# A change to a kernel

A Trainium2 kernel in Tile for eight cores. Each change is traced through the code before it is run; then its result is given, and at the end why.

## The inputs

From the reference program:

~~~python
D_MODEL = 1024
BATCH = 1
SEQ = 2048
DEPTH = 1
CHUNK = 64
SB_BLOCK = 128
PLE_DIM = 256
MIX_WIDTH = D_MODEL
SB_WIDTH = MIX_WIDTH // 2
ML_WIDTH = MIX_WIDTH - SB_WIDTH
SB_HEADS = 8
SB_HEAD_DIM = SB_WIDTH // SB_HEADS
ML_HEADS = 4
ML_HEAD_DIM = ML_WIDTH // ML_HEADS
CONV_K = 4
EPS = 1e-6
SPLIT_SIZES = (SB_WIDTH, SB_WIDTH, SB_WIDTH, SB_WIDTH, ML_WIDTH, ML_WIDTH, ML_WIDTH, ML_WIDTH, ML_WIDTH, ML_HEADS, ML_HEADS)
N_IN = 4 * SB_WIDTH + 5 * ML_WIDTH + 2 * ML_HEADS
kernel_name = 'hybrid_stickbreaking_mlstm_block'
_drawn_inputs = setup_float32
def setup_float32(seed: int = 0) -> dict:
    key = jax.random.key(0)
    ks = jax.random.split(key, 15)
    nrm = jax.random.normal
    f32 = jnp.float32
    return {
        'x': nrm(ks[0], (BATCH, SEQ, D_MODEL), f32),
        'p': nrm(ks[1], (DEPTH, BATCH, SEQ, PLE_DIM), f32),
        'pre_norm_w': 1.0 + 0.05 * nrm(ks[2], (DEPTH, D_MODEL), f32),
        'w_in': nrm(ks[3], (DEPTH, D_MODEL, N_IN), f32) * D_MODEL ** -0.5,
        'ml_conv_w': nrm(ks[4], (DEPTH, CONV_K, 2 * ML_WIDTH), f32) * CONV_K ** -0.5,
        'ml_conv_b': 0.02 * nrm(ks[5], (DEPTH, 2 * ML_WIDTH), f32),
        'ml_i_bias': 0.1 * nrm(ks[6], (DEPTH, ML_HEADS), f32),
        'ml_f_bias': jnp.linspace(3.0, 6.0, ML_HEADS, dtype=f32)[None, :] + 0.01 * nrm(ks[7], (DEPTH, ML_HEADS), f32),
        'sb_norm_w': 1.0 + 0.05 * nrm(ks[8], (DEPTH, SB_WIDTH), f32),
        'ml_norm_w': 1.0 + 0.05 * nrm(ks[9], (DEPTH, ML_WIDTH), f32),
        'w_out': nrm(ks[10], (DEPTH, MIX_WIDTH, D_MODEL), f32) * MIX_WIDTH ** -0.5,
        'post_norm_w': 1.0 + 0.05 * nrm(ks[11], (DEPTH, D_MODEL), f32),
        'ple_w_up': nrm(ks[12], (DEPTH, PLE_DIM, D_MODEL), f32) * PLE_DIM ** -0.5,
        'ple_w_gate': nrm(ks[13], (DEPTH, D_MODEL, D_MODEL), f32) * D_MODEL ** -0.5,
        'ple_b_gate': 0.02 * nrm(ks[14], (DEPTH, D_MODEL), f32),
    }
def setup_float32(seed=0):
    import zlib
    import numpy as np
    out = dict(_drawn_inputs(seed))
    spreads = {}
    factors = {'ml_conv_b': 5.754, 'ml_i_bias': 64.0, 'ple_b_gate': 22.889}
    for name, (base, spread) in spreads.items():
        noise = np.random.default_rng([zlib.crc32(name.encode()), seed]).standard_normal(out[name].shape)
        drawn = base * np.exp(spread * noise) if base else spread * noise
        out[name] = __import__('jax').numpy.asarray(drawn.astype(out[name].dtype))
    for name, factor in factors.items():
        out[name] = (out[name] * factor).astype(out[name].dtype)
    return out
def setup_inputs():
    return {k: jnp.asarray(v).astype(jnp.bfloat16) for k, v in setup_float32(0).items()}
~~~

## The kernel

This version passes the check below. Parts that the changes do not touch are left out, as marked.

~~~python
import math
from contextlib import ExitStack
import concourse.bass as bass
from concourse import mybir
from concourse.libnrt import PhysicalAddress, get_dma_mask_from_physical, logical_to_physical_core_id
AF = mybir.ActivationFunctionType
ALU = mybir.AluOpType
AX = mybir.AxisListType
F32 = mybir.dt.float32
BF = mybir.dt.bfloat16
FH = mybir.dt.float16
EPS = 1e-6
GROUPS = [list(range(8))]
NOSYNC = mybir.DependencyInfo(mybir.DependencyClass.NoSync, mybir.DependencyReason.DATA)
def input_shard_spec():
    return {}
class ActOrder:
    SETS = {AF.Tanh: 0, AF.Exp: 0, AF.Softplus: 1}
    def __init__(self, tc):
        self.tc, self.nc = tc, tc.nc
        self.prev, self.cur, self.which = [], [], None
    def __call__(self, out, in_, func, **kw):
        inst = self.nc.scalar.activation(out, in_, func, **kw)
        s = self.SETS.get(func)
        if s is None:
            return inst
        if s != self.which:
            self.prev, self.cur, self.which = self.cur, [], s
        for p in self.prev:
            self.tc.add_manual_dep(inst.ins, p.ins.name, NOSYNC, reason="act table order")
        self.cur.append(inst)
        return inst
def kernel(tc, ins, outs):
# ... lines 34 to 37 left out
    with ExitStack() as st:
        con = st.enter_context(tc.sbuf_pool(name="con", bufs=1))
        big = st.enter_context(tc.sbuf_pool(name="big", bufs=2))
        sb = st.enter_context(tc.sbuf_pool(name="sb", bufs=2))
        pj = st.enter_context(tc.psum_pool(name="pj", bufs=2))
        pz = st.enter_context(tc.psum_pool(name="pz", bufs=3))
        po_ = st.enter_context(tc.psum_pool(name="po", bufs=1))
        pm = st.enter_context(tc.psum_pool(name="pm", bufs=2))
        def bank(name):
            return pm.tile([128, 512], F32, tag="pm", name=name)
        def tbank(name):
            return pm.tile([128, 8, 128], BF, tag="pm", name=name)
        ENG = mybir.EngineType
        sched = tc.manual_schedule(engines={ENG.SP, ENG.Activation, ENG.DVE, ENG.Pool, ENG.PE})
        sched.__enter__()
        xt = {}
        fin = [con.tile([128, 1024], BF, name=f"fin{c}") for c in range(2)]
        def load_x(key, row):
            t = sb.tile([128, 1024], BF, tag="xt", bufs=4, name="xt")
            d = nc.sync.dma_start(out=t[:], in_=x[row, :])
            xt[key] = t
            return d
# ... lines 60 to 66 left out
        prew = con.tile([128, 8], BF, name="prew")
        with nc.allow_non_contiguous_dma(reason="small per-channel vector"):
            nc.scalar.dma_start(out=prew[:], in_=ins["pre_norm_w"][0].rearrange("(k p) -> p k", p=128))
        wqk = con.tile([128, 8, 128], BF, name="wqk")
        wml = con.tile([128, 8, 128], BF, name="wml")
        wt = con.tile([128, 8, 322], BF, name="wt")
        wif = con.tile([128, 8, 5], BF, name="wif")
        def wsl(dst, off, n):
            nc.sync.dma_start(out=dst, in_=w_in[:, bass.ds(off, n)].rearrange("(k p) c -> p k c", p=128))
# ... lines 76 to 85 left out
        convw = con.tile([128, 4], BF, name="convw")
        convb = con.tile([128, 1], BF, name="convb")
        ifb = con.tile([128, 2], BF, name="ifb")
# ... lines 89 to 95 left out
        warm = con.tile([128, 1], F32, name="warm")
        nc.vector.memset(warm[:], 0.0)
        act(warm[:], warm[:], AF.Tanh)
        mhalf = con.tile([128, 4], F32, name="mhalf")
        nc.vector.memset(mhalf[:], -0.5)
        idb = con.tile([128, 128], BF, name="idb")
        idf = con.tile([128, 128], F32, name="idf")
# ... lines 103 to 105 left out
        def rsqrt(ssq, n, w, tag="", bufs=2):
            p = ssq.shape[0]
            ms = sb.tile([p, w], F32, tag=f"ms{w}{tag}", name="ms", bufs=bufs)
            nc.vector.tensor_scalar(ms[:], ssq, 1.0 / n, EPS, op0=ALU.mult, op1=ALU.add)
            r = sb.tile([p, w], F32, tag=f"rs{w}{tag}", name="rs", bufs=bufs)
            nc.gpsimd.tensor_tensor(r[:], ms[:], mhalf[0:p, 0:w], ALU.pow)
            return r
        xL = [big.tile([128, 8, 512], BF, tag="xl", bufs=2, name=f"xL{e}") for e in range(2)]
        xG = big.tile([128, 8, 8, 128], BF, tag="xg", bufs=1, name="xG")
        def norm_a(t):
            junk = sb.tile([128, 1024], BF, tag="junk", bufs=1, name="junk")
            ssq = sb.tile([128, 1], F32, tag="ssq", bufs=3, name="ssq")
            act(junk[:], t[:], AF.Square, accum_out=ssq[:])
            return t, rsqrt(ssq[:], 1024, 1, "x", 3)
        def norm_b(tr):
            t, r = tr
            u = sb.tile([128, 1024], BF, tag="r1k", bufs=2, name="u")
            nc.vector.tensor_scalar(u[:], t[:], r[:], None, op0=ALU.mult)
            tp = tbank("tp")
            for k in range(8):
                nc.tensor.transpose(tp[:, k, :], u[:, 128 * k : 128 * k + 128], idb[:])
            return tp
        def warm_pe(n):
            for _ in range(n):
                w = pz.tile([128, 512], F32, tag="z", name="w")
                nc.tensor.matmul(w[:], fin[1][:, 0:128], fin[1][:, 0:512], start=True, stop=True)
        def norm_c(tp, dst):
            nc.vector.tensor_copy(dst, tp[:])
        def fold(w, n):
            for k in range(8):
                nc.vector.tensor_scalar(w[:, k, 0:n], w[:, k, 0:n], prewf[:, k : k + 1], None, op0=ALU.mult)
        qk = con.tile([128, 2048], BF, name="qk")
        dup = con.tile([128, 2048], BF, name="dup")
        mlT = con.tile([128, 2, 2048], BF, name="mlT")
        tok = con.tile([128, 16, 322], BF, name="tok")
        gif = con.tile([128, 2, 16], F32, name="gif")
        gz = con.tile([128, 16, 128], BF, name="gz")
        go = con.tile([128, 16, 64], BF, name="go")
        cT = con.tile([128, 16], F32, name="cT")
        eg = con.tile([128, 4, 16], F32, name="eg")
        DT = con.tile([128, 16, 128], BF, name="DT")
        msgS = [con.tile([128, 8, 64], BF, name=f"msgS{c}") for c in range(2)]
        rcvS = [con.tile([128, 8, 64], BF, name=f"rcvS{c}") for c in range(2)]
        msgM = [con.tile([128, 8, 33], F32, name=f"msgM{c}") for c in range(2)]
        rcvM = [con.tile([128, 8, 33], F32, name=f"rcvM{c}") for c in range(2)]
        def bf_view(m):
            return m[:].rearrange("p r f -> p (r f)").bitcast(BF).rearrange("p (r f) -> p r f", r=8)
        C32 = con.tile([128, 65], F32, name="C32")
        m0 = con.tile([1, 1], F32, name="m0")
        evac = {}
        def x_rhs(p, k):
            return xL[p // 3][:, k, :] if p in (0, 3) else xG[:, 4 * (p - 1) : 4 * p, k, :]
        def x_lhs(p, q, k):
            return xL[p // 3][:, k, 128 * q : 128 * q + 128] if p in (0, 3) else xG[:, 4 * (p - 1) + q, k, :]
        def tokens(p):
            for q in range(4):
                i = 4 * p + q
                ps = pj.tile([128, 512], F32, tag="pj", name="ps")
                for k in range(8):
                    nc.tensor.matmul(ps[:, 0:322], x_lhs(p, q, k), wt[:, k, :], start=(k == 0), stop=(k == 7))
                    if k == 3:
                        yield
                evac["t", i] = nc.vector.tensor_copy(tok[:, i, 0:320], ps[:, 0:320])
                nc.vector.tensor_tensor(gif[:, :, i], ps[:, 320:322], ifb[:], ALU.add)
                yield
        mine = sb.tile([128, 8, 128], BF, tag="t8", bufs=2, name="mine")
        aa, bb_ = {}, {}
        prewf = con.tile([128, 8], F32, name="prewf")
        tiles = [(xt[t], xL[0][:, :, 128 * t : 128 * t + 128]) for t in range(4)] + [(xt["own"], mine[:])]
        warm_pe(11)
        for step in range(7):
# ... lines 177 to 185 left out
        warm_pe(2)
        nc.vector.tensor_tensor(wt[:, :, 320:322], wif[:, :, 0:5:4], prewf[:].unsqueeze(2).to_broadcast([128, 8, 2]), ALU.mult)
        fold(wt, 320)
        tk0 = tokens(0)
        for _ in range(4):
            next(tk0)
        fold(wqk, 128)
        sched.__exit__(None, None, None)
        fold(wml, 128)
        with tc.collective(replica_groups=GROUPS, shared_outs=[xG[:]], sems=1) as cc:
            inc = cc.remote_dma_broadcast_einops(
                xG[:].rearrange("p r k t -> p r (k t)"), mine[:].rearrange("p k t -> p (k t)"),
                remote_sem=cc.sems[0], repeat="R p f -> S p R f")
            cc.wait_inc(cc.sems[0], inc, acquire=[xG[:]])
        def norm_T(t, dst):
            norm_c(norm_b(norm_a(t)), dst)
        mneg4 = con.tile([128, 4, 128], BF, name="mneg4")
        nc.gpsimd.memset(mneg4[:], 0.0)
        nc.gpsimd.affine_select(out=mneg4[:], in_=mneg4[:], pattern=[[0, 4], [1, 128]], compare_op=ALU.is_ge, fill=-30000.0, base=0, channel_multiplier=-1)
        mstr = con.tile([128, 128], BF, name="mstr")
        nc.gpsimd.memset(mstr[:], 0.0)
        nc.gpsimd.affine_select(out=mstr[:], in_=mstr[:], pattern=[[1, 128]], compare_op=ALU.is_gt, fill=-1e9, base=0, channel_multiplier=-1)
        all8 = con.tile([128, 128], FH, name="all8")
        nc.gpsimd.memset(all8[:], -8.0)
        tri8 = con.tile([128, 128], FH, name="tri8")
        nc.gpsimd.affine_select(out=tri8[:], in_=all8[:], pattern=[[-1, 128]], compare_op=ALU.is_ge, fill=0.0, base=0, channel_multiplier=1)
        sel = con.tile([96, 8], BF, name="sel")
        nc.gpsimd.memset(sel[:], 0.0)
        for g in range(3):
            nc.gpsimd.affine_select(out=sel[:], in_=sel[:], pattern=[[-1, 8]], compare_op=ALU.not_equal, fill=1.0, base=-32 * g, channel_multiplier=1)
        ones8 = con.tile([8, 128], F32, name="ones8")
        nc.vector.memset(ones8[:], 1.0)
        ones1b = con.tile([1, 128], BF, name="ones1b")
        nc.vector.memset(ones1b[:], 1.0)
        LNS = math.log(128 ** -0.5 / 4.0)
        xres = [con.tile([128, 1024], BF, name=f"xres{c}") for c in range(2)]
        ptok = [con.tile([128, 256], BF, name=f"ptok{c}") for c in range(2)]
        nwb = con.tile([128, 1024], BF, name="nwb")
        postw = con.tile([128, 1024], BF, name="postw")
        bg = con.tile([1, 1024], BF, name="bg")
        wu = con.tile([128, 2, 1024], BF, name="wu")
        SYNC = mybir.DependencyInfo(mybir.DependencyClass.Sync, mybir.DependencyReason.DATA)
        def late_loads():
            ds = []
            for c in range(2):
                ds.append(nc.sync.dma_start(out=xres[c][:], in_=x[bass.ds(c * 1024 + pid * 128, 128), :]))
                ds.append(nc.sync.dma_start(out=ptok[c][:], in_=ins["p"][0, 0][bass.ds(c * 1024 + pid * 128, 128), :]))
            ds.append(nc.sync.dma_start(out=wu[:], in_=ins["ple_w_up"][0].rearrange("(k p) c -> p k c", p=128)))
            for e, nm in enumerate(("sb_norm_w", "ml_norm_w")):
                ds.append(nc.sync.dma_start(out=nwb[:, 512 * e : 512 * e + 512], in_=ins[nm][0:1, :].to_broadcast([128, 512])))
            ds.append(nc.sync.dma_start(out=postw[:], in_=ins["post_norm_w"][0:1, :].to_broadcast([128, 1024])))
            ds.append(nc.sync.dma_start(out=bg[:], in_=ins["ple_b_gate"][0:1, :]))
        nc.gpsimd.memset(tok[:, :, 320:321], 1.0)
        nc.gpsimd.memset(C32[:], 0.0)
        nc.gpsimd.memset(m0[:], 0.0)
        rawprev = [None]
        copies = []
        def behind_copies(d):
            for c in copies:
                tc.add_manual_dep(d.ins, c.ins.name, NOSYNC, reason="queue order")
        def sb_features(p):
            ts_ = slice(512 * p, 512 * p + 512)
            ps = pj.tile([128, 512], F32, tag="pj", name="ps")
            for k in range(8):
                nc.tensor.matmul(ps[:], wqk[:, k, :], x_rhs(p, k), start=(k == 0), stop=(k == 7))
                if k == 3:
                    yield
            evac[p] = nc.scalar.copy(qk[:, ts_], ps[:])
            nc.sync.dma_start(out=dup[0:64, ts_], in_=qk[64:128, ts_])
            nc.sync.dma_start(out=dup[64:128, ts_], in_=qk[0:64, ts_])
            yield
        def ml_features(p):
            ts_ = slice(512 * p, 512 * p + 512)
            ps = pj.tile([128, 512], F32, tag="pj", name="ps")
            for k in range(8):
                nc.tensor.matmul(ps[:], wml[:, k, :], x_rhs(p, k), start=(k == 0), stop=(k == 7))
                if k == 3:
                    yield
            raw = sb.tile([128, 515], BF, tag="raw", name="raw")
            if p == 0:
                nc.gpsimd.memset(raw[:, 0:3], 0.0)
            else:
                nc.vector.tensor_copy(raw[:, 0:3], rawprev[0][:, 512:515])
            rawprev[0] = raw
            nc.scalar.copy(raw[:, 3:515], ps[:])
            acc = sb.tile([128, 512], F32, tag="acc", name="acc")
            nc.vector.tensor_scalar(acc[:], raw[:, 0:512], convw[:, 0:1], convb[:], op0=ALU.mult, op1=ALU.add)
            for j in range(1, 4):
                nc.vector.scalar_tensor_tensor(acc[:], raw[:, j : j + 512], convw[:, j : j + 1], acc[:], op0=ALU.mult, op1=ALU.add)
            accs[p] = acc
            yield
        accs = {}
        def ml_finish(p):
            ts_ = slice(512 * p, 512 * p + 512)
            acc = accs[p]
            sg = sb.tile([128, 512], BF, tag="sg", name="sg")
            act(sg[:], acc[:], AF.Tanh, scale=0.5)
            mlm = sb.tile([128, 512], BF, tag="mlm", name="mlm", bufs=1)
            nc.vector.scalar_tensor_tensor(mlm[:], sg[:], 1.0, acc[:], op0=ALU.add, op1=ALU.mult)
            gat = sb.tile([128, 8, 512], BF, tag="gat", name="gat")
            with tc.collective(replica_groups=GROUPS, shared_outs=[gat[:]], sems=1) as cc:
                inc = cc.remote_dma_broadcast_einops(gat[:], mlm[:], remote_sem=cc.sems[0], repeat="R p f -> S p R f")
                cc.wait_inc(cc.sems[0], inc, acquire=[gat[:]])
            gats[p] = gat
        gats = {}
        def ml_fetch(p):
            ts_, gat = slice(512 * p, 512 * p + 512), gats[p]
            copies.append(nc.sync.dma_start(out=mlT[:, :, ts_], in_=gat[:, bass.ds(head * 2, 2), :]))
        def tokens_act(p):
            g4 = slice(4 * p, 4 * p + 4)
            th = sb.tile([128, 4, 192], BF, tag="th", name="th")
            act(th[:], tok[:, g4, 64:256], AF.Tanh, scale=0.5)
            nc.gpsimd.tensor_scalar(go[:, g4, :], th[:, :, 0:64], 1.0, None, op0=ALU.add)
            nc.vector.scalar_tensor_tensor(gz[:, g4, :], th[:, :, 64:192], 1.0, tok[:, g4, 128:256], op0=ALU.add, op1=ALU.mult)
        def gates_pre(h):
            i8 = slice(8 * h, 8 * h + 8)
            tp = bank("tp")
            for g in range(2):
                nc.tensor.transpose(tp[0:8, 128 * g : 128 * g + 128], gif[:, g, i8], idf[:])
            sp = sb.tile([8, 128], F32, tag="sp8", name="sp", bufs=1)
            act(sp[:], tp[0:8, 128:256], AF.Softplus, scale=-1.0)
            ig = sb.tile([8, 128], F32, tag="ig", name="ig", bufs=1)
            nc.vector.tensor_copy(ig[:], tp[0:8, 0:128])
            return sp, ig
        def gates(h, sp, ig):
            i8 = slice(8 * h, 8 * h + 8)
            nB = sb.tile([8, 128], F32, tag="nB", name="nB", bufs=1)
            nc.vector.tensor_tensor_scan(nB[:], ones8[:], sp[:], 0.0, op0=ALU.mult, op1=ALU.add)
            trio = sb.tile([8, 3, 128], F32, tag="trio", name="trio", bufs=1)
            c = trio[:, 0, :]
            nc.vector.tensor_add(c, ig[:], nB[:])
            Mx = sb.tile([8, 128], F32, tag="Mx", name="Mx", bufs=1)
            nc.vector.tensor_tensor_scan(Mx[:], c, c, -1e30, op0=ALU.max, op1=ALU.max)
            yield
            rp = bank("rp")
            nc.tensor.transpose(rp[0:1, 0:8], Mx[:, 127:128], idf[0:8, 0:8])
            nc.tensor.transpose(rp[0:1, 8:16], nB[:, 127:128], idf[0:8, 0:8])
            yield
            rows = sb.tile([1, 2, 8], F32, tag="rows", name="rows", bufs=1)
            nc.vector.tensor_copy(rows[:].rearrange("p a b -> p (a b)"), rp[0:1, 0:16])
            mrow = sb.tile([1, 9], F32, tag="mrow", name="mrow", bufs=1)
            nc.vector.tensor_copy(mrow[:, 0:1], m0[:])
            nc.vector.tensor_tensor_scan(mrow[:, 1:9], rows[:, 0, :], rows[:, 1, :], m0[:], op0=ALU.max, op1=ALU.subtract)
            mn = sb.tile([1, 16], F32, tag="mn", name="mn", bufs=1)
# ... lines 330 to 336 left out
            mB = sb.tile([128, 17], F32, tag="mB", name="mB", bufs=1)
            nc.vector.tensor_copy(mB[:, 0:16], bp[:, 0:16])
            nc.vector.tensor_copy(mB[0:8, 16:17], bp[0:8, 16:17])
            N = trio[:, 1, :]
            nc.vector.tensor_scalar(N, Mx[:], mB[0:8, 16:17], None, op0=ALU.max)
            nc.vector.tensor_sub(trio[:, 2, :], nB[:], N)
            parts = []
            for nm, s0, mul, add in (("pN", N, -1.0, 0.0), ("pc", c, 1.0, LNS)):
                f = sb.tile([8, 128], F32, tag="f" + nm, name="f" + nm, bufs=1)
                nc.vector.tensor_scalar(f[:], s0, mul, add, op0=ALU.mult, op1=ALU.add)
                pp = sb.tile([96, 128], BF, tag=nm, name=nm, bufs=1)
                nc.gpsimd.memset(pp[:], 0.0)
                for g in range(3):
                    nc.vector.tensor_copy(pp[32 * g : 32 * g + 8, :], f[:])
                    if g < 2:
                        nc.vector.tensor_sub(f[:], f[:], pp[32 * g : 32 * g + 8, :])
                parts.append(pp)
            yield
            cp = bank("cp")
            for g in range(3):
                nc.tensor.transpose(cp[:, 8 * g : 8 * g + 8], trio[:, g, :], idf[0:8, 0:8])
            yield
            nc.vector.tensor_scalar(cT[:, i8], cp[:, 0:8], LNS, None, op0=ALU.add)
            ev = sb.tile([128, 4, 8], F32, tag="ev", name="ev", bufs=1)
            nc.vector.tensor_sub(ev[:, 0, :], mB[:, 0:8], cp[:, 8:16])
            nc.vector.tensor_copy(ev[:, 1, :], cp[:, 16:24])
            nc.vector.tensor_sub(ev[:, 2, :], cT[:, i8], mB[:, 8:16])
            nc.vector.tensor_sub(ev[:, 3, :], mB[:, 0:8], mB[:, 8:16])
            act(eg[:, :, i8], ev[:], AF.Exp)
            for g in range(2):
                dp = bank("dp")
                nc.tensor.matmul(dp[:], idb[:], mneg4[:].rearrange("p a b -> p (a b)"), start=True, stop=False)
                for j in range(4):
                    i = 4 * g + j
                    js = slice(128 * j, 128 * j + 128)
                    nc.tensor.matmul(dp[:, js], sel[:, i : i + 1].to_broadcast([96, 128]), parts[0][:], start=False, stop=False)
                    nc.tensor.matmul(dp[:, js], parts[1][:], sel[:, i : i + 1].to_broadcast([96, 128]), start=False, stop=(j == 3))
                act(DT[:, 8 * h + 4 * g : 8 * h + 4 * g + 4, :].rearrange("p a b -> p (a b)"), dp[:], AF.Exp)
                yield
        def ml_group(g, m):
            i4 = slice(4 * g, 4 * g + 4)
            q4 = slice((4 * g) % 8, (4 * g) % 8 + 4)
            t0 = 512 * g
            qT = lambda j: mlT[:, 0, t0 + 128 * j : t0 + 128 * j + 128]
            kT = lambda j: mlT[:, 1, t0 + 128 * j : t0 + 128 * j + 128]
            tp = tbank("tp")
            for j in range(4):
                nc.tensor.transpose(tp[:, j, :], kT(j), idb[:])
            kt = sb.tile([128, 4, 128], BF, tag="kt", name="kt", bufs=1)
            nc.scalar.copy(kt[:], tp[:, 0:4, :])
            yield
            s = bank("s")
            for j in range(4):
                nc.tensor.matmul(s[:, 128 * j : 128 * j + 128], kT(j), qT(j), start=True, stop=True)
            yield
            W = sb.tile([128, 4, 128], BF, tag="W", name="W", bufs=1)
            nc.vector.tensor_mul(W[:].rearrange("p a b -> p (a b)"), s[:], DT[:, i4, :].rearrange("p a b -> p (a b)"))
            vw = sb.tile([128, 4, 65], BF, tag="vw", name="vw", bufs=1)
            nc.gpsimd.tensor_tensor(vw[:], tok[:, i4, 256:321], eg[:, 2, i4].unsqueeze(2).to_broadcast([128, 4, 65]), ALU.mult)
            yield
            cp = bank("cp")
            for j in range(4):
                nc.tensor.matmul(cp[:, 65 * j : 65 * j + 65], kt[:, j, :], vw[:, j, :], start=True, stop=True)
            yield
            Cb = sb.tile([128, 4, 65], BF, tag="Cb", name="Cb", bufs=1)
            for j in range(4):
                i = 4 * g + j
                nc.vector.tensor_copy(Cb[:, j, :], C32[:])
                nc.vector.scalar_tensor_tensor(C32[:], C32[:], eg[:, 3, i : i + 1], cp[:, 65 * j : 65 * j + 65], op0=ALU.mult, op1=ALU.add)
            yield
            ni = bank("ni")
            for j in range(4):
                nc.tensor.matmul(ni[:, 65 * j : 65 * j + 65], qT(j), Cb[:, j, :], start=True, stop=True)
            yield
            num = sb.tile([128, 4, 65], F32, tag="num", name="num", bufs=1)
            v4 = lambda b: b[:, 0:260].rearrange("p (a b) -> p a b", a=4)
            nc.vector.tensor_tensor(num[:], v4(ni), eg[:, 0, i4].unsqueeze(2).to_broadcast([128, 4, 65]), ALU.mult)
            n = bank("n")
            for j in range(4):
                nc.tensor.matmul(n[:, 65 * j : 65 * j + 65], W[:, j, :], tok[:, 4 * g + j, 256:321], start=True, stop=True)
            yield
            nc.vector.tensor_tensor(num[:], num[:], v4(n), ALU.add)
            den = sb.tile([128, 4], F32, tag="den", name="den", bufs=1)
            nc.vector.scalar_tensor_tensor(den[:], num[:, :, 64], -1.0, eg[:, 1, i4], op0=ALU.mult, op1=ALU.max)
            nc.vector.tensor_tensor(den[:], den[:], num[:, :, 64], ALU.max)
            rd = sb.tile([128, 4], F32, tag="rd", name="rd", bufs=1)
            nc.vector.reciprocal(rd[:], den[:])
            hg = sb.tile([128, 4, 64], F32, tag="hg", name="hg", bufs=1)
            nc.vector.tensor_tensor(hg[:], go[:, i4, :], rd[:].unsqueeze(2).to_broadcast([128, 4, 64]), ALU.mult)
            hh = sb.tile([128, 4, 64], F32, tag="hh", name="hh", bufs=1)
            nc.vector.tensor_tensor(hh[:], num[:, :, 0:64], hg[:], ALU.mult)
            nc.vector.tensor_tensor(hg[:], hh[:], hh[:], ALU.mult)
            nc.vector.tensor_reduce(m[:, q4, 32:33], hg[:], AX.X, ALU.add)
            nc.vector.tensor_tensor(bf_view(m)[:, q4, 0:64], hh[:], gz[:, i4, 64:128], ALU.mult)
            yield
        def zpair(s, b, last):
            zs = []
            for bb in (b, b - 1):
                c0 = 128 * max(0, bb - 4 * s)
                z = pz.tile([128, 512], F32, tag="z", name="z")
                if bb >= 4 * s:
                    nc.tensor.matmul(z[:, c0 : c0 + 128], idb[:], mstr[:], start=True, stop=False)
                zs.append((bb, c0, z))
            for e, (bb, c0, z) in enumerate(zs):
                ks = slice(128 * bb, 128 * bb + 128)
                diag = bb >= 4 * s
                for c1, c2 in ((c0 + 128, 512), (c0, c0 + 128)) if diag else ((0, 512),):
                    if c1 == c2:
                        continue
                    qs = slice(512 * s + c1, 512 * s + c2)
                    lh, rh = (dup[0:64, ks], qk[0:64, qs]) if e == 0 else (qk[64:128, ks], dup[64:128, qs])
                    nc.tensor.matmul(z[:, c1:c2], lh, rh, start=not diag, stop=last and c1 in (0, c0))
            return zs
        def sb_keep(s):
            spt = sb.tile([128, 12 + 4 * (s % 2), 512], FH, tag=f"spt{s % 2}", name="spt", bufs=1)
            kept[s] = spt
            nc.gpsimd.memset(spt[:, 4 * s + 3, 256:384], 0.0)
            for b in range(4 * s + 3, 0, -2):
                for bb, c0, z in zpair(s, b, True):
                    act(spt[:, bb, c0:512], z[:, c0:512], AF.Softplus, scale=0.125)
                yield
        def sb_attend(s, m):
            spt = kept[s]
            o = po_.tile([128, 4, 64], F32, tag="o", name="o")
            R = None
            def weigh(todo):
                for bb, c0, aT in todo:
                    for j in range(c0 // 128, 4):
                        nc.tensor.matmul(o[:, j, :], aT[:, 128 * j : 128 * j + 128], tok[:, bb, 0:64], start=(bb == 4 * s + 3), stop=(bb == 0 and j == 3))
            before = []
            for b in range(4 * s + 3, 0, -2):
                now = []
                for bb, c0, z in zpair(s, b, False):
                    r0 = min(512, c0 + 128) if bb >= 4 * s else 0
                    if bb == 4 * s + 2:
                        R = spt[:, bb + 1, :]
                    elif bb < 4 * s + 2:
                        Rn = sb.tile([128, 512], FH, tag="R", bufs=3, name="R")
                        nc.vector.tensor_tensor(Rn[:, r0:512], spt[:, bb + 1, r0:512], R[:, r0:512], ALU.add)
                        if bb >= 4 * s:
                            nc.vector.memset(Rn[:, r0 - 128 : r0], 0.0)
                        R = Rn[:]
                    if bb < 4 * s + 3:
                        nc.tensor.matmul(z[:, r0:512], all8[:], R[:, r0:512], start=False, stop=False)
                    nc.tensor.matmul(z[:, c0:512], tri8[:], spt[:, bb, c0:512], start=False, stop=True)
                    aT = sb.tile([128, 512], BF, tag="aT", bufs=4, name="aT")
                    act(aT[:, c0:512], z[:, c0:512], AF.Exp, scale=0.125)
                    now.append((bb, c0, aT))
                    if bb == b:
                        yield
                weigh(before)
                before = now
                yield
            weigh(before)
            i4 = slice(4 * s, 4 * s + 4)
            q4 = slice((4 * s) % 8, (4 * s) % 8 + 4)
            sq = sb.tile([128, 4, 64], F32, tag="on", name="sq", bufs=1)
            act(sq[:], o[:], AF.Square)
            ssq = sb.tile([128, 4], F32, tag="ssq4", name="ssq", bufs=1)
            nc.vector.tensor_reduce(ssq[:].unsqueeze(2), sq[:], AX.X, ALU.add)
            r = rsqrt(ssq[:], 64, 4, "s")
            on = sb.tile([128, 4, 64], F32, tag="on", name="on", bufs=1)
            nc.vector.tensor_tensor(on[:], o[:], r[:].unsqueeze(2).to_broadcast([128, 4, 64]), ALU.mult)
            nc.vector.tensor_tensor(m[:, q4, :], on[:], gz[:, i4, 0:64], ALU.mult)
            yield
        kept = {}
        def exchange(src, dst):
            with tc.collective(replica_groups=GROUPS, shared_outs=[dst[:]], sems=1) as cc:
                inc = cc.remote_dma_broadcast_einops(dst[:], src[:], remote_sem=cc.sems[0], rearrange="R p S f -> S p R f")
                cc.wait_inc(cc.sems[0], inc, acquire=[dst[:]])
        pT = [con.tile([128, 2, 128], BF, name=f"pT{c}") for c in range(2)]
        def ple_T(c):
            tp = tbank("tp")
            for k in range(2):
                nc.tensor.transpose(tp[:, k, :], ptok[c][:, 128 * k : 128 * k + 128], idb[:])
            nc.vector.tensor_scalar(pT[c][:], tp[:, 0:2, :], 0.5, None, op0=ALU.mult)
        late = {}
        def tail_ml(c):
            wo = late["wom"]
            y = rcvM[c]
            sq = sb.tile([128, 4], F32, tag="sq4", name="sq4")
            yq = y[:].rearrange("p (h two) f -> p h two f", two=2)
            nc.vector.tensor_add(sq[:], yq[:, :, 0, 32], yq[:, :, 1, 32])
            r4 = rsqrt(sq[:], 512, 4, "t")
            yn = sb.tile([128, 4, 128], BF, tag="yn", name="yn", bufs=1)
            for h in range(4):
                nc.vector.scalar_tensor_tensor(
                    yn[:, h, :].rearrange("p (two f) -> p two f", two=2), bf_view(y)[:, 2 * h : 2 * h + 2, 0:64], r4[:, h : h + 1],
                    nwb[:, 512 + 128 * h : 640 + 128 * h].rearrange("p (two f) -> p two f", two=2), op0=ALU.mult, op1=ALU.mult)
            yT = sb.tile([128, 4, 128], BF, tag="yT", name="yT", bufs=1)
            tp = tbank("tp")
            for k in range(4):
                nc.tensor.transpose(tp[:, k, :], yn[:, k, :], idb[:])
            nc.scalar.copy(yT[:], tp[:, 0:4])
            yield
            po = [pj.tile([128, 512], F32, tag="pj", name="po") for _ in range(2)]
            for h in range(2):
                for k in range(4):
                    nc.tensor.matmul(po[h][:], yT[:, k, :], wo[:, k, 512 * h : 512 * h + 512], start=(k == 0), stop=False)
                yield
            pos[c] = po
        pos = {}
        def tail(c):
            po, wo = pos[c], late["wos"]
            yn = sb.tile([128, 512], BF, tag="yn", name="yn", bufs=1)
            nc.vector.tensor_mul(yn[:], rcvS[c][:].rearrange("p r f -> p (r f)"), nwb[:, 0:512])
            yT = sb.tile([128, 4, 128], BF, tag="yT", name="yT", bufs=1)
            tp = tbank("tp")
            for k in range(4):
                nc.tensor.transpose(tp[:, k, :], yn[:, 128 * k : 128 * k + 128], idb[:])
            nc.vector.tensor_copy(yT[:], tp[:, 0:4])
            yield
            ssq = sb.tile([128, 2], F32, tag="ssqo", name="ssqo")
            for h in range(2):
                for k in range(4):
                    nc.tensor.matmul(po[h][:], yT[:, k, :], wo[:, k, 512 * h : 512 * h + 512], start=False, stop=(k == 3))
                junk = sb.tile([128, 1024], BF, tag="junk", bufs=1, name="junk")
                act(junk[:, 0:512], po[h][:], AF.Square, accum_out=ssq[:, h : h + 1])
                yield
            s1 = sb.tile([128, 1], F32, tag="s1", name="s1")
            nc.vector.tensor_add(s1[:], ssq[:, 0:1], ssq[:, 1:2])
            r = rsqrt(s1[:], 1024, 1, "t")
            hfs[c] = hf = [sb.tile([128, 512], F32, tag="xt", bufs=4, name="hf") for _ in range(2)]
            hb = sb.tile([128, 1024], BF, tag="r1k", bufs=2, name="hb")
            hTs[c] = hT = sb.tile([128, 8, 128], BF, tag="t8", bufs=2, name="hT")
            tp = tbank("tp")
            for h in range(2):
                hs = slice(512 * h, 512 * h + 512)
                pn = sb.tile([128, 512], F32, tag="acc", name="pn")
                nc.vector.scalar_tensor_tensor(pn[:], po[h][:], r[:], postw[:, hs], op0=ALU.mult, op1=ALU.mult)
                nc.vector.tensor_add(hb[:, hs], pn[:], xres[c][:, hs])
                nc.gpsimd.tensor_add(hf[h][:], pn[:], xres[c][:, hs])
                for k in range(4):
                    nc.tensor.transpose(tp[:, 4 * h + k, :], hb[:, 512 * h + 128 * k : 512 * h + 128 * k + 128], idb[:])
                nc.scalar.copy(hT[:, 4 * h : 4 * h + 4], tp[:, 4 * h : 4 * h + 4])
                yield
        hfs, hTs = {}, {}
        def tail_gate(c):
            hf, hT = hfs[c], hTs[c]
            for hs in PIECES[c]:
                h, w, lo = hs.start // 512, hs.stop - hs.start, slice(hs.start % 512, hs.start % 512 + hs.stop - hs.start)
                pu = pz.tile([128, 512], F32, tag="z", name="pu") if c else pj.tile([128, 512], F32, tag="pj", name="pu")
                for k in range(2):
                    nc.tensor.matmul(pu[:, 0:w], pT[c][:, k, :], wu[:, k, hs], start=(k == 0), stop=(k == 1))
                yield
                pg = pj.tile([128, 512], F32, tag="pj", name="pg")
                nc.tensor.matmul(pg[:, 0:w], ones1b[:], bg[:, hs], start=True, stop=False)
                for k in range(8):
                    nc.tensor.matmul(pg[:, 0:w], hT[:, k, :], late[f"wg{h}"][:, k, lo], start=False, stop=(k == 7))
                g = sb.tile([128, 512], BF, tag="sg", name="g")
                act(g[:, 0:w], pg[:, 0:w], AF.Tanh, scale=0.5)
                t = sb.tile([128, 512], F32, tag="acc", name="t")
                nc.vector.scalar_tensor_tensor(t[:, 0:w], g[:, 0:w], 1.0, pu[:, 0:w], op0=ALU.add, op1=ALU.mult)
                nc.vector.tensor_add(fin[c][:, hs], t[:, 0:w], hf[h][:, lo])
                yield
        def output_all(c):
            for h in range(2):
                hs = slice(512 * h, 512 * h + 512)
                og = sb.tile([128, 8, 512], BF, tag="gat", name="og")
                with tc.collective(replica_groups=GROUPS, shared_outs=[og[:]], sems=1) as cc:
                    inc = cc.remote_dma_broadcast_einops(og[:], fin[c][:, hs], remote_sem=cc.sems[0], repeat="R p f -> S p R f")
                    cc.wait_inc(cc.sems[0], inc, acquire=[og[:]])
                nc.sync.dma_start(out=out[0, 1024 * c : 1024 * c + 1024, hs].rearrange("(r p) f -> p r f", p=128), in_=og[:])
        PIECES = ((slice(0, 512), slice(512, 1024)), (slice(0, 512), slice(512, 768), slice(768, 1024)))
        def output_rank0(c):
            pieces = PIECES[c]
            bufs = [sb.tile([128, 8, 512], BF, tag="gat", name="og") for _ in range(2)]
            og = [bufs[hs.start // 512][:, :, hs.start % 512 : hs.start % 512 + hs.stop - hs.start] for hs in pieces]
            rows = out[0, 1024 * c : 1024 * c + 1024, :]
            with tc.collective(replica_groups=GROUPS, shared_outs=[o[:] for o in bufs], sems=len(pieces)) as cc:
                for arm in tc.SwitchCoreId([mybir.EngineType.Pool]):
                    rank = arm.logical % 8
                    root = logical_to_physical_core_id(arm.logical - rank, arm.node_id_4, trn_type="TRN2")
                    mask = lambda phys: get_dma_mask_from_physical(phys, root)
                    if rank:
                        to = PhysicalAddress.from_phys(root, node_id=arm.node_id_4)
                        for o, sem, hs in zip(og, cc.sems, pieces):
                            cc.remote_dma(o[:, rank, :], fin[c][:, hs], remote_sem=sem, pid=to.pnc, routing_id=to.rid, dma_engine_mask=mask(arm.pa.phys))
                    else:
                        total = 0
                        for r in range(1, 8):
                            total += bin(mask(logical_to_physical_core_id(arm.logical + r, arm.node_id_4, trn_type="TRN2"))).count("1")
                        cc.wait_entry_barrier(synchronizes=[o[:] for o in bufs])
                        for o, sem, hs in zip(og, cc.sems, pieces):
                            nc.gpsimd.dma_start(out=rows[0:128, hs], in_=fin[c][:, hs])
                            cc.wait_inc(sem, total, acquire=[o])
                            nc.gpsimd.dma_start(out=rows[128:1024, hs].rearrange("(r p) f -> p r f", p=128), in_=o[:, 1:8, :])
        def load_wo_ml():
            late["wom"] = t = big.tile([128, 4, 1024], BF, tag="xl", bufs=2, name="wom")
            behind_copies(nc.sync.dma_start(out=t[:], in_=ins["w_out"][0][512:1024, :].rearrange("(k p) c -> p k c", p=128)))
        def load_wg(h, dst):
            behind_copies(nc.sync.dma_start(out=dst, in_=ins["ple_w_gate"][0][:, 512 * h : 512 * h + 512].rearrange("(k p) c -> p k c", p=128)))
            late[f"wg{h}"] = dst
        def load_wo_sb_wg():
            t = big.tile([128, 2, 4096], BF, tag="xg", bufs=1, name="wosg")
            late["wos"] = t[:, 0, :].rearrange("p (k c) -> p k c", k=4)
            behind_copies(nc.sync.dma_start(out=late["wos"], in_=ins["w_out"][0][0:512, :].rearrange("(k p) c -> p k c", p=128)))
            load_wg(0, t[:, 1, :].rearrange("p (k c) -> p k c", k=8))
        def load_wg1():
            t = big.tile([128, 8, 512], BF, tag="xl", bufs=2, name="wg1")
            load_wg(1, t[:])
        def chain(*gens):
            for g in gens:
                yield from g() if callable(g) else g
        def call(f, *a):
            f(*a)
            return
            yield
        def run(main, *others):
            owed = [0.0] * len(others)
            for _ in main:
                for e, (g, rate) in enumerate(others):
                    owed[e] += rate
                    while owed[e] > 0.999:
                        owed[e] -= 1.0
                        next(g, None)
        for t in range(12, 16):
            d = load_x(t, slice(128 * t, 128 * t + 128))
            tc.add_manual_dep(d.ins, evac["t", 1].ins.name, SYNC, reason="late load")
        with tc.manual_schedule(engines={ENG.PE, ENG.Pool, ENG.SP}):
            def last_tiles():
                for t in range(12, 16):
                    norm_T(xt[t], xL[1][:, :, 128 * (t - 12) : 128 * (t - 11)])
                    yield
            run(tk0)
            tokens_act(0)
            run(chain(sb_features(0), ml_features(0), sb_features(1)))
            late_loads()
            ml_finish(0)
            keep = chain(sb_keep(0), sb_keep(1))
            lt = last_tiles()
            bulk = chain(tokens(1), ml_features(1))
            run(bulk, (chain(iter([0]), keep), 0.8), (lt, 0.5))
            run(chain(keep, lt))
            gp = gates_pre(0)
            ml_finish(1)
            load_wo_ml()
            ml_fetch(0)
            tokens_act(1)
            nc.gpsimd.tensor_scalar(nwb[:, 0:512], nwb[:, 0:512], 0.5, None, op0=ALU.mult)
            nc.gpsimd.tensor_scalar(nwb[:, 512:1024], nwb[:, 512:1024], 0.25, None, op0=ALU.mult)
            bulk = chain(ml_features(2), call(ml_finish, 2), ml_features(3), call(ml_fetch, 1), call(ml_finish, 3), sb_features(2), sb_features(3))
            lat = chain(gates(0, *gp), ml_group(0, msgM[0]), ml_group(1, msgM[0]), call(exchange, msgM[0], rcvM[0]))
            run(chain(sb_attend(0, msgS[0]), sb_attend(1, msgS[0])), (bulk, 0.8), (lat, 0.8))
            exchange(msgS[0], rcvS[0])
            run(bulk, (lat, 1))
            ml_fetch(2)
            ml_fetch(3)
            for c in range(2):
                ple_T(c)
            keep = chain(sb_keep(2), sb_keep(3))
            run(chain(tokens(2), call(load_wo_sb_wg), tokens(3)), (keep, 0.9), (lat, 1.2))
            run(chain(keep, lat))
            load_wg1()
            gp = gates_pre(1)
            tokens_act(2)
            tokens_act(3)
            lat = chain(gates(1, *gp), ml_group(2, msgM[1]), ml_group(3, msgM[1]), call(exchange, msgM[1], rcvM[1]))
            tl = chain(iter([0, 0, 0]), tail_ml(0), chain(lambda: tail(0)), chain(lambda: tail_gate(0)))
            run(chain(sb_attend(2, msgS[1]), sb_attend(3, msgS[1])), (lat, 1), (tl, 1))
            run(chain(tl, lat))
            exchange(msgS[1], rcvS[1])
            output_all(0)
            run(chain(tail_ml(1)))
            warm_pe(8)
            run(chain(tail(1), chain(lambda: tail_gate(1))))
        output_rank0(1)
~~~

## The check

Each version is built for the chip and then run in the instruction-level simulator with its race detector on. The run must end, and the outputs must be finite and agree with the reference within bounds. A version can fail by a data race, a semaphore race, a deadlock, NaN or inf, wrong values, a read of memory that it has not written, or a refusal by the build. The simulator fills memory that was never written with NaN and refuses most reads of bytes that still belong to an earlier tile. Tile gives a tile its slot at its first write; tiles of one tag take their slots in the order in which the code first writes them, while other ready work may be reordered; a deadlock over slots is found when the kernel is built.

## Change 1, to the kernel above

~~~diff
--- before.py
+++ after.py
@@ -215,6 +215,9 @@
             nc.gpsimd.affine_select(out=sel[:], in_=sel[:], pattern=[[-1, 8]], compare_op=ALU.not_equal, fill=1.0, base=-32 * g, channel_multiplier=1)
         ones8 = con.tile([8, 128], F32, name="ones8")
         nc.vector.memset(ones8[:], 1.0)
+        split = {nm: con.tile([96, 128], BF, name=nm) for nm in ("pN", "pc")}
+        for t in split.values():
+            nc.gpsimd.memset(t[:], 0.0)
         ones1b = con.tile([1, 128], BF, name="ones1b")
         nc.vector.memset(ones1b[:], 1.0)
         LNS = math.log(128 ** -0.5 / 4.0)
@@ -280,7 +283,7 @@
             acc = accs[p]
             sg = sb.tile([128, 512], BF, tag="sg", name="sg")
             act(sg[:], acc[:], AF.Tanh, scale=0.5)
-            mlm = sb.tile([128, 512], BF, tag="mlm", name="mlm", bufs=1)
+            mlm = sb.tile([128, 512], BF, tag="mlm", name="mlm", bufs=2)
             nc.vector.scalar_tensor_tensor(mlm[:], sg[:], 1.0, acc[:], op0=ALU.add, op1=ALU.mult)
             gat = sb.tile([128, 8, 512], BF, tag="gat", name="gat")
             with tc.collective(replica_groups=GROUPS, shared_outs=[gat[:]], sems=1) as cc:
@@ -293,10 +296,10 @@
             copies.append(nc.sync.dma_start(out=mlT[:, :, ts_], in_=gat[:, bass.ds(head * 2, 2), :]))
         def tokens_act(p):
             g4 = slice(4 * p, 4 * p + 4)
-            th = sb.tile([128, 4, 192], BF, tag="th", name="th")
-            act(th[:], tok[:, g4, 64:256], AF.Tanh, scale=0.5)
-            nc.gpsimd.tensor_scalar(go[:, g4, :], th[:, :, 0:64], 1.0, None, op0=ALU.add)
-            nc.vector.scalar_tensor_tensor(gz[:, g4, :], th[:, :, 64:192], 1.0, tok[:, g4, 128:256], op0=ALU.add, op1=ALU.mult)
+            th = sb.tile([128, 4, 128], BF, tag="th", name="th")
+            act(go[:, g4, :], tok[:, g4, 64:128], AF.Tanh, scale=0.5)
+            act(th[:], tok[:, g4, 128:256], AF.Tanh, scale=0.5)
+            nc.vector.scalar_tensor_tensor(gz[:, g4, :], th[:], 1.0, tok[:, g4, 128:256], op0=ALU.add, op1=ALU.mult)
         def gates_pre(h):
             i8 = slice(8 * h, 8 * h + 8)
             tp = bank("tp")
@@ -317,6 +320,7 @@
             Mx = sb.tile([8, 128], F32, tag="Mx", name="Mx", bufs=1)
             nc.vector.tensor_tensor_scan(Mx[:], c, c, -1e30, op0=ALU.max, op1=ALU.max)
             yield
+            yield
             rp = bank("rp")
             nc.tensor.transpose(rp[0:1, 0:8], Mx[:, 127:128], idf[0:8, 0:8])
             nc.tensor.transpose(rp[0:1, 8:16], nB[:, 127:128], idf[0:8, 0:8])
@@ -344,17 +348,18 @@
             for nm, s0, mul, add in (("pN", N, -1.0, 0.0), ("pc", c, 1.0, LNS)):
                 f = sb.tile([8, 128], F32, tag="f" + nm, name="f" + nm, bufs=1)
                 nc.vector.tensor_scalar(f[:], s0, mul, add, op0=ALU.mult, op1=ALU.add)
-                pp = sb.tile([96, 128], BF, tag=nm, name=nm, bufs=1)
-                nc.gpsimd.memset(pp[:], 0.0)
+                pp = split[nm]
                 for g in range(3):
                     nc.vector.tensor_copy(pp[32 * g : 32 * g + 8, :], f[:])
                     if g < 2:
                         nc.vector.tensor_sub(f[:], f[:], pp[32 * g : 32 * g + 8, :])
                 parts.append(pp)
             yield
+            yield
             cp = bank("cp")
             for g in range(3):
                 nc.tensor.transpose(cp[:, 8 * g : 8 * g + 8], trio[:, g, :], idf[0:8, 0:8])
+            yield
             yield
             nc.vector.tensor_scalar(cT[:, i8], cp[:, 0:8], LNS, None, op0=ALU.add)
             ev = sb.tile([128, 4, 8], F32, tag="ev", name="ev", bufs=1)
@@ -392,11 +397,12 @@
             W = sb.tile([128, 4, 128], BF, tag="W", name="W", bufs=1)
             nc.vector.tensor_mul(W[:].rearrange("p a b -> p (a b)"), s[:], DT[:, i4, :].rearrange("p a b -> p (a b)"))
             vw = sb.tile([128, 4, 65], BF, tag="vw", name="vw", bufs=1)
-            nc.gpsimd.tensor_tensor(vw[:], tok[:, i4, 256:321], eg[:, 2, i4].unsqueeze(2).to_broadcast([128, 4, 65]), ALU.mult)
+            nc.vector.tensor_tensor(vw[:], tok[:, i4, 256:321], eg[:, 2, i4].unsqueeze(2).to_broadcast([128, 4, 65]), ALU.mult)
             yield
             cp = bank("cp")
             for j in range(4):
                 nc.tensor.matmul(cp[:, 65 * j : 65 * j + 65], kt[:, j, :], vw[:, j, :], start=True, stop=True)
+            yield
             yield
             Cb = sb.tile([128, 4, 65], BF, tag="Cb", name="Cb", bufs=1)
             for j in range(4):
@@ -422,7 +428,7 @@
             rd = sb.tile([128, 4], F32, tag="rd", name="rd", bufs=1)
             nc.vector.reciprocal(rd[:], den[:])
             hg = sb.tile([128, 4, 64], F32, tag="hg", name="hg", bufs=1)
-            nc.vector.tensor_tensor(hg[:], go[:, i4, :], rd[:].unsqueeze(2).to_broadcast([128, 4, 64]), ALU.mult)
+            nc.vector.scalar_tensor_tensor(hg[:], go[:, i4, :], 1.0, rd[:].unsqueeze(2).to_broadcast([128, 4, 64]), op0=ALU.add, op1=ALU.mult)
             hh = sb.tile([128, 4, 64], F32, tag="hh", name="hh", bufs=1)
             nc.vector.tensor_tensor(hh[:], num[:, :, 0:64], hg[:], ALU.mult)
             nc.vector.tensor_tensor(hg[:], hh[:], hh[:], ALU.mult)
@@ -553,41 +559,60 @@
                 junk = sb.tile([128, 1024], BF, tag="junk", bufs=1, name="junk")
                 act(junk[:, 0:512], po[h][:], AF.Square, accum_out=ssq[:, h : h + 1])
                 yield
+            pns = []
+            for h in range(2):
+                pn = sb.tile([128, 512], F32, tag="acc", name="pn")
+                nc.vector.tensor_tensor(pn[:], po[h][:], postw[:, 512 * h : 512 * h + 512], ALU.mult)
+                pns.append(pn)
             s1 = sb.tile([128, 1], F32, tag="s1", name="s1")
             nc.vector.tensor_add(s1[:], ssq[:, 0:1], ssq[:, 1:2])
             r = rsqrt(s1[:], 1024, 1, "t")
-            hfs[c] = hf = [sb.tile([128, 512], F32, tag="xt", bufs=4, name="hf") for _ in range(2)]
-            hb = sb.tile([128, 1024], BF, tag="r1k", bufs=2, name="hb")
+            yield
+            yield
+            hbs[c] = hb = sb.tile([128, 1024], BF, tag="r1k", bufs=2, name="hb")
             hTs[c] = hT = sb.tile([128, 8, 128], BF, tag="t8", bufs=2, name="hT")
+            if c:
+                gate_up(c)
             tp = tbank("tp")
             for h in range(2):
                 hs = slice(512 * h, 512 * h + 512)
-                pn = sb.tile([128, 512], F32, tag="acc", name="pn")
-                nc.vector.scalar_tensor_tensor(pn[:], po[h][:], r[:], postw[:, hs], op0=ALU.mult, op1=ALU.mult)
-                nc.vector.tensor_add(hb[:, hs], pn[:], xres[c][:, hs])
-                nc.gpsimd.tensor_add(hf[h][:], pn[:], xres[c][:, hs])
+                nc.vector.scalar_tensor_tensor(hb[:, hs], pns[h][:], r[:], xres[c][:, hs], op0=ALU.mult, op1=ALU.add)
                 for k in range(4):
                     nc.tensor.transpose(tp[:, 4 * h + k, :], hb[:, 512 * h + 128 * k : 512 * h + 128 * k + 128], idb[:])
                 nc.scalar.copy(hT[:, 4 * h : 4 * h + 4], tp[:, 4 * h : 4 * h + 4])
                 yield
-        hfs, hTs = {}, {}
+        hbs, hTs, pus = {}, {}, {}
+        def gate_up(c):
+            pus[c] = []
+            for h in range(2):
+                hs = slice(512 * h, 512 * h + 512)
+                pu = pz.tile([128, 512], F32, tag="z", name="pu")
+                for k in range(2):
+                    nc.tensor.matmul(pu[:], pT[c][:, k, :], wu[:, k, hs], start=(k == 0), stop=(k == 1))
+                pus[c].append(pu)
         def tail_gate(c):
-            hf, hT = hfs[c], hTs[c]
+            hb, hT = hbs[c], hTs[c]
             for hs in PIECES[c]:
                 h, w, lo = hs.start // 512, hs.stop - hs.start, slice(hs.start % 512, hs.start % 512 + hs.stop - hs.start)
-                pu = pz.tile([128, 512], F32, tag="z", name="pu") if c else pj.tile([128, 512], F32, tag="pj", name="pu")
-                for k in range(2):
-                    nc.tensor.matmul(pu[:, 0:w], pT[c][:, k, :], wu[:, k, hs], start=(k == 0), stop=(k == 1))
-                yield
+                if c:
+                    pu = pus[c][h][:, lo]
+                else:
+                    pu = pj.tile([128, 512], F32, tag="pj", name="pu")
+                    for k in range(2):
+                        nc.tensor.matmul(pu[:], pT[c][:, k, :], wu[:, k, hs], start=(k == 0), stop=(k == 1))
+                    pu = pu[:]
+                    yield
                 pg = pj.tile([128, 512], F32, tag="pj", name="pg")
                 nc.tensor.matmul(pg[:, 0:w], ones1b[:], bg[:, hs], start=True, stop=False)
                 for k in range(8):
                     nc.tensor.matmul(pg[:, 0:w], hT[:, k, :], late[f"wg{h}"][:, k, lo], start=False, stop=(k == 7))
+                    if k == 3 and not c:
+                        yield
                 g = sb.tile([128, 512], BF, tag="sg", name="g")
                 act(g[:, 0:w], pg[:, 0:w], AF.Tanh, scale=0.5)
                 t = sb.tile([128, 512], F32, tag="acc", name="t")
-                nc.vector.scalar_tensor_tensor(t[:, 0:w], g[:, 0:w], 1.0, pu[:, 0:w], op0=ALU.add, op1=ALU.mult)
-                nc.vector.tensor_add(fin[c][:, hs], t[:, 0:w], hf[h][:, lo])
+                nc.vector.scalar_tensor_tensor(t[:, 0:w], g[:, 0:w], 1.0, pu, op0=ALU.add, op1=ALU.mult)
+                nc.vector.tensor_add(fin[c][:, hs], t[:, 0:w], hb[:, hs])
                 yield
         def output_all(c):
             for h in range(2):
@@ -666,7 +691,7 @@
             keep = chain(sb_keep(0), sb_keep(1))
             lt = last_tiles()
             bulk = chain(tokens(1), ml_features(1))
-            run(bulk, (chain(iter([0]), keep), 0.8), (lt, 0.5))
+            run(bulk, (chain(iter([0]), keep), 0.8), (chain(iter([0, 0, 0]), lt), 0.6))
             run(chain(keep, lt))
             gp = gates_pre(0)
             ml_finish(1)
@@ -689,15 +714,11 @@
             run(chain(keep, lat))
             load_wg1()
             gp = gates_pre(1)
-            tokens_act(2)
-            tokens_act(3)
             lat = chain(gates(1, *gp), ml_group(2, msgM[1]), ml_group(3, msgM[1]), call(exchange, msgM[1], rcvM[1]))
-            tl = chain(iter([0, 0, 0]), tail_ml(0), chain(lambda: tail(0)), chain(lambda: tail_gate(0)))
-            run(chain(sb_attend(2, msgS[1]), sb_attend(3, msgS[1])), (lat, 1), (tl, 1))
+            tl = chain(iter([0] * 3), call(tokens_act, 2), iter([0] * 2), call(tokens_act, 3), iter([0]), tail_ml(0), chain(lambda: tail(0)), chain(lambda: tail_gate(0)), call(output_all, 0), chain(lambda: tail_ml(1)))
+            run(chain(sb_attend(2, msgS[1]), sb_attend(3, msgS[1])), (lat, 1.1), (tl, 1))
+            exchange(msgS[1], rcvS[1])
             run(chain(tl, lat))
-            exchange(msgS[1], rcvS[1])
-            output_all(0)
-            run(chain(tail_ml(1)))
             warm_pe(8)
             run(chain(tail(1), chain(lambda: tail_gate(1))))
         output_rank0(1)
~~~

### Trace

1. The diff, hunk by hunk.
 - `split`: two `con` tiles `pN` and `pc`, [96,128] BF, memset once on Pool.
 - `mlm`: bufs 1 to 2.
 - `tokens_act`: `th` shrinks to [128,4,128], `go` receives the raw tanh, and the Pool add goes.
 - `gates`: three extra `yield`s; `pp = split[nm]` replaces a per-call tile and memset.
 - `ml_group`: `vw` moves from Pool to DVE, one extra `yield`, and `hg` becomes `(go + 1) * rd`.
 - `tail`: `pns` (tag `acc`) are formed before `rsqrt`, two extra `yield`s, `hf` is dropped, and `gate_up` takes two `z` banks when `c` is 1.
 - `tail_gate`: uses `pus` or a `pj` bank, an extra `yield` for `c` 0, and reads `hb`.
 - First-half `run`: `lt` is wrapped in `chain(iter([0, 0, 0]), lt)`, rate 0.6.
 - Last `run`: `tokens_act(2)`, `tokens_act(3)`, `output_all(0)` and `tail_ml(1)` move into `tl`; `lat` gets 1.1; `exchange(msgS[1], ...)` comes before the remainder of `tl` and `lat`.

2. `split`. Do rows outside 0-7, 32-39 and 64-71 stay zero on the second use? Both calls write only `pp[32 * g : 32 * g + 8, :]`, and the memset precedes them. The second call's writes against the first call's matmul reads are ordinary tile dependencies. The names differ, so the two tiles do not share a slot. Closed.

3. `tokens_act` and `hg`. The old `go` was tanh + 1. The new line computes `op0=ALU.add` with 1.0, then `op1=ALU.mult` by `rd`, the same product. `th[:]` and `gz[:, g4, :]` are both [128,4,128]. `vw` on DVE has SBUF operands starting at partition 0. `mlm` grows by 1 KiB while `th` shrinks and `hf` goes. Closed.

4. `tail` and `tail_gate`. The `pns` tensor_tensor has one PSUM input, `po[h]`, so the limit of one PSUM tensor input per VectorE instruction in the Trainium skill's PSUM page holds. `hb = pns * r + xres` equals the old sum, rounded to BF before the final add. For `c` 1, `gate_up` runs in `tail(1)` before `tail_gate(1)` reads `pus[1]`, and two of three `z` banks are taken. Two `pns` fill the two `acc` slots, and both are read before `t` needs one. Closed.

5. The first-half `run`. `bulk` is `tokens(1)` (two yields for each of four `q`, 8) and `ml_features(1)` (2): 10 trips.
 - `keep`: 10 × 0.8 = 8 steps. One goes to the zero, six to `sb_keep(0)` (b = 3, 1) and `sb_keep(1)` (b = 7, 5, 3, 1); the eighth ends it.
 - `lt`: 0.6 per trip gives 0.6, 1.2, 0.8, 1.4, 1.0, so a step at trips 2, 4 and 5, then 7, 9 and 10: six steps. The first three consume the zeros; the others do t = 12, 13, 14.

 So `lt` is suspended after t = 14 with t = 15 owed. Does `run(chain(keep, lt))` finish it? The wrapper built in the argument list is suspended inside `yield from g() if callable(g) else g` with `g` being `lt`. Nothing outside the call holds the wrapper. When `run` returns, its reference count reaches zero and Python closes it. Closing a generator suspended in `yield from` closes its delegate, so `lt` is closed. The following `chain(keep, lt)` then finds `lt` finished and yields nothing.

6. Was that hazard already there for `keep`? Its wrapper has the same form, but step 5 shows `keep` exhausted inside the run, so nothing remained to lose. The old `(lt, 0.5)` passed `lt` bare, still held by the variable, and five steps exhaust its four tiles. The loss is new.

7. What misses the write? `norm_T(xt[15], xL[1][:, :, 384:512])` is never issued, and `last_tiles` holds the only printed writer of those columns for t = 15. The first reader is `ml_features(3)` in the next `bulk`: `x_rhs(3, k)` is `xL[1][:, k, :]`, all 512 columns. `sb_features(3)` and `tokens(3)` (q = 3) read them too. `xL[1]` is one of the first two `xl` tiles and there are two slots, so no earlier `xl` tile left bytes there. The matmul reads columns that were never written.

8. The last `run`. Main trips: `sb_attend(2)` has 6 values of `b` with two yields each plus one, 13; `sb_attend(3)` has 8, hence 17; 30 in all. Are the moved `tokens_act` calls early enough? `tl` advances one step per trip: `tokens_act(2)` at step 4, `tokens_act(3)` at step 6. `sb_attend(2)` reads `gz` after its twelfth yield. `ml_group(2)` reads `go` in its ninth segment, after at least 9 gate yields. Both come later. Closed.

9. Is `tail_ml(1)` late enough for `rcvM[1]`? `tl` steps: 6 up to `tokens_act(3)`; 7-9 `tail_ml(0)`; 10-16 `tail(0)` (1 + 2 + 2 + 2); 17-22 `tail_gate(0)` (two pieces, three yields each). Step 23, at trip 23, runs `output_all(0)` and the first segment of `tail_ml(1)`, which reads `rcvM[1]` in `nc.vector.tensor_add(sq[:], ...)`.

10. On the other side, `gates(1)` has 2 + 1 + 2 + 2 + 2 = 9 printed yields; lines 330 to 336 are left out and could only add more. Each `ml_group` has 9. So `call(exchange, msgM[1], rcvM[1])` runs at `lat` step 28 or later. At trip 23, `lat` has made 25 steps (25.3 owed), inside `ml_group(3)`. Step 28 needs trip 26. Thus `tail_ml(1)` is traced before the only writer of `rcvM[1]`. The read has no earlier write to depend on, and the exchange would then be ordered after it.

11. `exchange(msgS[1], rcvS[1])` now follows the whole main run, which writes all of `msgS[1]`, and precedes `tail(1)`. `output_all(0)` follows `tail_gate(0)` inside `tl`. In `tl`, `tail_ml(1)` takes its `pj` banks after `tail_gate(0)` has consumed its own. These close.

12. Weighing. Two faults are certain on every schedule, because both are fixed when the program is traced. The dropped tile t = 15 leaves `xL[1]` columns 384 to 511 unwritten and is met first in execution, at `ml_features(3)`. The early `tail_ml(1)` reads `rcvM[1]` before anything has written it. Both are reads of never-written memory. If the reading instruction were allowed through, the NaN fill would spread, so NaN is the nearest alternative; a build complaint about `rcvM[1]`, whose first access is a read, is a smaller one. The forecast is a read of memory that was never written.

Verdict before the run: it reads memory that it has not written, or goes out of bounds (chance of passing: 3 in 100).

### Result

The version read memory that it had not written, or went out of bounds.

~~~text
concourse.bass_interp.WorkerFailure: Worker process crashed during simulation: 1 (exit code 1), 2 (exit code 1), 3 (exit code 1), 4 (exit code 1), 5 (exit code 1), 6 (exit code 1), 7 (exit code 1), 8 (exit code 1)
Worker 1 raised RuntimeError: Attempt to read data for sbuf tensor xL1_169 (id: 25) accessed memory that's partially uninitialized
(The other workers' errors are in this exception's `raised`, and on stderr.)
~~~

## Trying a fix

Step 5 found it: the message's `xL1_169` is `xL[1]`, partly unwritten because the closed wrapper drops t = 15. Holding the wrapper in `lt` repairs that. Step 10 found the same missing-write fault in `rcvM[1]`; putting `tail_ml(1)` behind its exchange inside `lat` fixes the order by construction.

~~~diff
--- before.py
+++ after.py
@@ -690,7 +690,7 @@
             ml_finish(0)
             keep = chain(sb_keep(0), sb_keep(1))
-            lt = last_tiles()
+            lt = chain(iter([0, 0, 0]), last_tiles())
             bulk = chain(tokens(1), ml_features(1))
-            run(bulk, (chain(iter([0]), keep), 0.8), (chain(iter([0, 0, 0]), lt), 0.6))
+            run(bulk, (chain(iter([0]), keep), 0.8), (lt, 0.6))
             run(chain(keep, lt))
             gp = gates_pre(0)
@@ -715,6 +715,6 @@
             load_wg1()
             gp = gates_pre(1)
-            lat = chain(gates(1, *gp), ml_group(2, msgM[1]), ml_group(3, msgM[1]), call(exchange, msgM[1], rcvM[1]))
-            tl = chain(iter([0] * 3), call(tokens_act, 2), iter([0] * 2), call(tokens_act, 3), iter([0]), tail_ml(0), chain(lambda: tail(0)), chain(lambda: tail_gate(0)), call(output_all, 0), chain(lambda: tail_ml(1)))
+            lat = chain(gates(1, *gp), ml_group(2, msgM[1]), ml_group(3, msgM[1]), call(exchange, msgM[1], rcvM[1]), chain(lambda: tail_ml(1)))
+            tl = chain(iter([0] * 3), call(tokens_act, 2), iter([0] * 2), call(tokens_act, 3), iter([0]), tail_ml(0), chain(lambda: tail(0)), chain(lambda: tail_gate(0)), call(output_all, 0))
             run(chain(sb_attend(2, msgS[1]), sb_attend(3, msgS[1])), (lat, 1.1), (tl, 1))
             exchange(msgS[1], rcvS[1])
~~~

The variable `lt` keeps the suspended generator alive, so the following run issues t = 15. In `lat`, the exchange is traced before `tail_ml(1)`. The new risk is the two `pj` banks: `tail_ml(1)` takes them at `lat` step 28 or later, hence trip 26 or later, while `tail_gate(0)` ends by trip 23. No tile is added. A second fault hidden in the moved tail or in the left-out lines remains possible, but passing is more likely. Chance of passing: 78 in 100.

The patched version passed the check.

The pass shows that in the simulator the patched version reads no unwritten byte of `xL[1]` or `rcvM[1]`; it was not run on a chip. The two cures were not tested apart. By the code both faults are mended. The waits gained are those of the readers on the writes that they need, which the kernel before the change had too. `tail_ml(1)` moves from `tl` to `lat`, at step 28 or later, and still falls inside the last main run by the printed yields.

## Why change 1 failed

The deciding rule is Python's: a generator suspended in `yield from` closes its delegate when its last holder goes. Before the change `lt` was passed bare, held by its variable, and five steps exhausted its four tiles.

The second rule is Tile's: a read depends only on writes traced before it, so the order in which the generators issue code decides whether `tail_ml(1)` waits for the exchange. The count that `cc.wait_inc` declares likewise holds, of this core's accesses of `dst`, only those that come after it in the code. Before the change it was traced after `lat` had been drained.

A chip would be harmed (not run): by the code, the last 128 tokens' projections would be formed from whatever bytes stood there.

The trace in hindsight. Step 5 decided it, with step 7 naming the unwritten columns. The recount agrees: six `lt` steps, 30 main trips, `tl` step 23 at `tail_ml(1)`, `lat` at 25. The second fault, in steps 9 and 10, rests on printed yields as a lower bound, since part of `gates` is left out; more yields there only delay the exchange. The failing run stopped at `xL1` and does not show it.

To carry over. When a generator that must be finished later is wrapped in a temporary chain passed to `run`, count the steps it gets: if it is left suspended, the wrapper's disposal closes it and its remaining writes are never issued.
